# A change to a kernel

A Trainium2 kernel in raw Bass. Each change is traced through the code before it is run; then its result is given, and at the end why.

## The inputs

From the reference program:

~~~python
D_MODEL = 1024
BATCH = 1
SEQ = 1024
DEPTH = 1
CTX_LEN = 256
GRID_W = 64
N_MOD = 6
D_FF = 4 * D_MODEL
CHUNK = 64
NORM_EPS = 1e-6
HY_C = D_MODEL // 4
HY_ORDER = 2
HY_SHORT = 3
HY_EMB = 33
HY_FH = 64
HY_DECAY_TARGET = 1e-2
HY_FAST_PCT = 0.3
HY_SLOW_PCT = 1.5
GLA_H = 4
GLA_VW = 3 * D_MODEL // 8
GLA_KW = GLA_VW // 2
GLA_DK = GLA_KW // GLA_H
GLA_DV = GLA_VW // GLA_H
GLA_RANK = 16
GLA_TAU = 16.0
GDN_H = 4
GDN_W = 3 * D_MODEL // 8
GDN_D = GDN_W // GDN_H
GDN_SHORT = 7
D_MIX = HY_C + GLA_VW + GDN_W
HY_IN = 3 * HY_C
GLA_IN = 2 * GLA_KW + 2 * GLA_VW + 2 * GLA_RANK
GDN_IN = 4 * GDN_W + 4 * GDN_H
IN_SIZES = (HY_IN, GLA_IN, GDN_IN)
N_IN = HY_IN + GLA_IN + GDN_IN
F32 = jnp.float32
DEPTH_2 = 2
ATT_HEADS = 8
ATT_KV_HEADS = 2
ATT_HEAD_DIM = 64
ATT_WIDTH = ATT_HEADS * ATT_HEAD_DIM
KV_WIDTH = ATT_KV_HEADS * ATT_HEAD_DIM
WINDOW = 128
BLOCK = 128
ROPE_BASE = 10000.0
M_HEADS = 4
M_HEAD_DIM = 128
M_WIDTH = M_HEADS * M_HEAD_DIM
CONV_K = 5
CHUNK_2 = 128
N_DIR = 2
def setup_inputs(seed=0):
    out = dict(first_inputs(seed))
    for name, value in second_inputs(seed + 1).items():
        if name != "x":
            out[name + "_2"] = value
    return out
def setup_inputs(seed=0):
    import zlib
    import numpy as np
    out = dict(_drawn_inputs(seed))
    spreads = {}
    factors = {'hy_conv_b': 2.907,
     'hy_sin_freq': 2.827,
     'gla_b_a': 8.0,
     'gla_norm_g': 4.985,
     'gdn_norm_g': 4.729,
     'b_ada_2': 6.131,
     'norm_g_2': 8.0,
     'conv_b_2': 64.0,
     'sink_2': 8.0,
     'head_g_2': 8.0,
     'final_g_2': 8.17}
    for name, (base, spread) in spreads.items():
        noise = np.random.default_rng([zlib.crc32(name.encode()), seed]).standard_normal(out[name].shape)
        drawn = base * np.exp(spread * noise) if base else spread * noise
        out[name] = __import__('jax').numpy.asarray(drawn.astype(out[name].dtype))
    for name, factor in factors.items():
        out[name] = (out[name] * factor).astype(out[name].dtype)
    return out
~~~

## The kernel

This version passes the check below. Parts that the changes do not touch are left out, as marked.

~~~python
import math
from contextlib import ExitStack
import numpy as np
import concourse.bass as bass
from concourse import mybir
F32 = mybir.dt.float32
I32 = mybir.dt.int32
ALU = mybir.AluOpType
ACT = mybir.ActivationFunctionType
AXX = mybir.AxisListType.X
T, TC, TT = 1024, 256, 1280
D = 1024
NEG = -1.0e30
BLKS = [(0, 512), (512, 512), (1024, 256)]
ENGINES = ("pe", "act", "dve", "pool", "sp")
class Item:
    __slots__ = ("eng", "fn", "after", "need", "val", "lane")
    def __init__(self, eng, fn, after, lane=None):
        self.eng, self.fn, self.after, self.lane = eng, fn, after, lane
        self.need, self.val = False, 0
class Calls:
    def matmul(self, *a, **k):
        return lambda e: e.matmul(*a, **k)
    def transpose(self, *a, **k):
        return lambda e: e.transpose(*a, **k)
    def activation(self, *a, **k):
        return lambda e: e.activation(*a, **k)
    def tensor_copy(self, *a, **k):
        return lambda e: e.tensor_copy(*a, **k)
    def tensor_tensor(self, *a, **k):
        return lambda e: e.tensor_tensor(*a, **k)
    def tensor_scalar(self, *a, **k):
        return lambda e: e.tensor_scalar(*a, **k)
    def scalar_tensor_tensor(self, *a, **k):
        return lambda e: e.scalar_tensor_tensor(*a, **k)
    def tensor_reduce(self, *a, **k):
        return lambda e: e.tensor_reduce(*a, **k)
    def tensor_tensor_scan(self, *a, **k):
        return lambda e: e.tensor_tensor_scan(*a, **k)
    def copy_predicated(self, *a, **k):
        return lambda e: e.copy_predicated(*a, **k)
    def reciprocal(self, *a, **k):
        return lambda e: e.reciprocal(*a, **k)
    def memset(self, *a, **k):
        return lambda e: e.memset(*a, **k)
    def dma_start(self, *a, **k):
        return lambda e: e.dma_start(*a, **k)
CALLS = Calls()
class Prog:
    def __init__(self, nc, ctx):
        self.nc, self.ctx = nc, ctx
        self.q = {e: [] for e in ENGINES}
        self.sem = {e: ctx.enter_context(nc.semaphore(f"s_{e}")) for e in ENGINES if e != "sp"}
        self.lanes = {}
        self.fence = {e: [] for e in ENGINES}
        self.outs = []
    def add(self, eng, fn, after, lane=None):
        flat = []
        for a in after:
            if isinstance(a, (list, tuple)):
                flat += [x for x in a if x is not None]
            elif a is not None:
                flat.append(a)
        flat += self.fence[eng]
        self.fence[eng] = []
        it = Item(eng, fn(CALLS), flat, lane)
        for a in flat:
            a.need = True
        self.q[eng].append(it)
        return it
    def pe(self, fn, *after):
        return self.add("pe", fn, after)
    def act(self, fn, *after):
        return self.add("act", fn, after + tuple(self.q["act"][-1:]))
    def dve(self, fn, *after):
        return self.add("dve", fn, after + tuple(x for x in self.q["dve"][-1:]))
    def pool(self, fn, *after):
        return self.add("pool", fn, after + tuple(self.q["pool"][-1:]))
    def dma(self, lane, fn, *after, eng="sp"):
        if lane not in self.lanes:
            self.lanes[lane] = [self.ctx.enter_context(self.nc.semaphore(f"l_{lane}")), 0]
        it = self.add(eng, fn, after, lane)
        self.lanes[lane][1] += 16
        it.val = self.lanes[lane][1]
        return it
    def barrier(self):
        last = []
        for e in ENGINES:
            comp = [x for x in self.q[e] if x.lane is None]
            last += comp[-1:]
        last += [x for x in self.pending if x is not None]
        self.pending = []
        for e in ENGINES:
            if e != "sp":
                self.fence[e] = self.fence[e] + last
    pending = []
    def emit(self, block):
        for e in ENGINES:
            n = 0
            for it in self.q[e]:
                if it.lane is None and it.need:
                    n += 1
                    it.val = n
        def run(e, eng):
            seen = {}
            for it in self.q[e]:
                for a in it.after:
                    key = ("lane", a.lane) if a.lane is not None else a.eng
                    if seen.get(key, 0) >= a.val:
                        continue
                    seen[key] = a.val
                    sem = self.lanes[a.lane][0] if a.lane is not None else self.sem[a.eng]
                    eng.wait_ge(sem, a.val)
                ins = it.fn(eng)
                if it.lane is not None:
                    ins.then_inc(self.lanes[it.lane][0], 16)
                elif it.need:
                    ins.then_inc(self.sem[e], 1)
            if e == "sp":
                for a in self.outs:
                    eng.wait_ge(self.lanes[a.lane][0], a.val)
        block.tensor(lambda eng: run("pe", eng))
        block.scalar(lambda eng: run("act", eng))
        block.vector(lambda eng: run("dve", eng))
        block.gpsimd(lambda eng: run("pool", eng))
        block.sync(lambda eng: run("sp", eng))
class Slot:
    def __init__(self, ap, lane=None):
        self.ap, self.free, self.lane, self.held = ap, [], lane, False
    def take(self):
        assert not self.held, "taken twice"
        self.held = True
        f, self.free = self.free, []
        return f
    def give(self, *toks):
        assert self.held
        self.held = False
        self.free = [t for t in toks if t is not None]
class Ring:
    def __init__(self, slots):
        self.slots, self.n = slots, 0
    def next(self):
        s = self.slots[self.n % len(self.slots)]
        self.n += 1
        return s, s.take()
def interleave(gens):
    gens = list(gens)
    while gens:
        for g in list(gens):
            try:
                next(g)
            except StopIteration:
                gens.remove(g)
def constants():
    c = {}
    f = np.float32
    c["c_ident"] = np.eye(128, dtype=f)
    sel = np.zeros((128, 8, 128), f)
    for d in range(2):
        for h in range(4):
            sel[32 * d + h, 4 * d + h, :] = 1.0
    c["c_sel"] = sel.reshape(128, 1024)
    rst = np.ones((128, 2, TT), f)
    rst[:, 0, 0::128] = 0.0
    rst[:, 1, 127::128] = 0.0
    c["c_rst"] = rst.reshape(128, 2 * TT)
    j, i = np.meshgrid(np.arange(128), np.arange(128), indexing="ij")
    mt = np.zeros((128, 2, 128), f)
    mt[:, 0] = np.where(i >= j, 0.0, NEG)
    mt[:, 1] = np.where(i <= j, 0.0, NEG)
    c["c_mt"] = mt.reshape(128, 256)
    lv = np.zeros((128, 2, 7, 128), f)
    for n in range(7):
        s = 1 << n
        same = (i // (2 * s)) == (j // (2 * s))
        lv[:, 0, n] = same & (j % (2 * s) < s) & (i % (2 * s) >= s)
        lv[:, 1, n] = same & (j % (2 * s) >= s) & (i % (2 * s) < s)
    c["c_lv"] = lv.reshape(128, 2 * 7 * 128)
    pm = np.zeros((128, 2, 4, 128), np.int32)
    pm[:, 0] = (i >= j)[:, None, :]
    pm[:, 1] = (i <= j)[:, None, :]
    c["c_pm"] = pm.reshape(128, 1024)
    sg = np.ones((128, 1), f)
    sg[64:] = -1.0
    c["c_sgn"] = sg
    q = np.arange(128)[:, None]
    k = np.arange(384)[None, :] - 128
    c["c_wm"] = np.where(np.abs(q - k) <= 128, 0.0, NEG).astype(f)
    inv = (10000.0 ** (-np.arange(0, 32, 2, dtype=f) / f(32))).astype(f)
    row = np.repeat(np.arange(T // 64), 64).astype(f)
    col = np.tile(np.arange(64), T // 64).astype(f)
    cos = np.zeros((128, T), f)
    sin = np.zeros((128, T), f)
    rt = np.zeros((128, 128), f)
    for p in range(128):
        dd = p % 64
        pos = row if dd < 32 else col
        ang = (pos * inv[dd % 16]).astype(f)
        cos[p], sin[p] = np.cos(ang), np.sin(ang)
        if dd % 32 < 16:
            rt[p + 16, p] = -1.0
        else:
            rt[p - 16, p] = 1.0
    c["c_cos"], c["c_sin"], c["c_rot"] = cos, sin, rt
    tt = np.linspace(0.0, 1.0, T, dtype=f)[:, None]
    fr = np.linspace(1e-4, 15, 16, dtype=f)
    w = (f(2 * math.pi) * np.arange(T, dtype=f) / f(T)).astype(f)
    ang = (w[:, None] * fr[None, :]).astype(f)
    z = np.concatenate([tt, np.cos(ang), -np.sin(ang)], axis=-1).astype(f)
    c["c_z"] = np.ascontiguousarray(z.T)
    deltas = np.abs(np.linspace(math.log(1e-2) / 1.5, math.log(1e-2) / 0.3, 256, dtype=f))
    dec = np.exp((-tt * deltas[None, :]).astype(f)).astype(f)
    perm = np.concatenate([np.arange(0, T, 2), np.arange(1, T, 2)])
    c["c_dec"] = np.ascontiguousarray(dec[perm])
    kk = np.arange(512)[None, :].astype(np.float64)
    tm = np.zeros((4, 512, 512))
    for e in range(2):
        t = (2 * np.arange(512) + e)[:, None].astype(np.float64)
        a = math.pi * (2 * kk + 1) * t / 2048.0
        tm[2 * e], tm[2 * e + 1] = np.cos(a), np.sin(a)
    c["c_dft"] = tm.astype(f)
    c["c_idft"] = (tm.transpose(0, 2, 1) / 1024.0).astype(f)
    return {k: np.ascontiguousarray(v) for k, v in c.items()}
SMALL_ROWS = {
    0: [("b_mod", 48), ("norm1_g", 8), ("norm2_g", 8), ("final_norm_g", 8), ("hy_conv_b", 6), ("c", 8),
        ("c_ctx", 8), ("c_2", 8), ("c_ctx_2", 8)],
    1: [("b_ada_2", 48), ("norm_g_2", 16), ("conv_b_2", 16), ("final_g_2", 8)],
    2: [("hy_conv_w", 18), ("conv_w_2", 80)],
    3: [("gdn_conv_w", 63)],
}
def build(nc, A, out):
    ctx = ExitStack()
    with ctx:
        P = Prog(nc, ctx)
        P.pending = []
        emit_all(nc, ctx, P, A, out)
        with nc.Block() as block:
            P.emit(block)
class Arena:
    def __init__(self, t, lo, hi):
        self.t, self.lo, self.hi, self.at = t, lo, hi, lo
    def reset(self, at=None):
        self.at = self.lo if at is None else at
    def get(self, *dims, parts=128, dt=F32):
        n = int(np.prod(dims))
        assert self.at + n <= self.hi, ("arena", self.at, n, self.hi)
        ap = self.t[0:parts, self.at:self.at + n]
        self.at += n
        if dt is not F32:
            ap = ap.bitcast(dt)
        if len(dims) == 2:
            ap = ap.rearrange("p (a b) -> p a b", a=dims[0])
        elif len(dims) == 3:
            ap = ap.rearrange("p (a b c) -> p a b c", a=dims[0], b=dims[1])
        return ap
def emit_all(nc, ctx, P, A, out):
    pe, act, dve, pool = P.pe, P.act, P.dve, P.pool
    total = 52800
    big = ctx.enter_context(nc.sbuf_tensor("big", [128, total], F32))
    psum = [ctx.enter_context(nc.psum_tensor(f"ps{i}", [128, 512], F32)) for i in range(8)]
    PSL = [Slot(p) for p in psum]
    xs = nc.dram_tensor("xs_scratch", [128, 8, TT], F32, kind="Internal").ap()
    hs = nc.dram_tensor("hs_scratch", [128, 8, TT], F32, kind="Internal").ap()
    CON = Arena(big, 0, 5900)
    ringm = Arena(big, 5900, 5900 + 4 * 2048)
    M0 = 14092
    R1 = Arena(big, total - 10240, total)
    CAT = Arena(big, M0, M0 + 10240)
    BR = Arena(big, M0 + 10240, total - 10240)
    W = Ring([Slot(ringm.get(2048), lane=f"w{i}") for i in range(4)])
    def wload(src, kt, n, parts=128):
        s, free = W.next()
        view = s.ap[0:parts, 0:kt * n].rearrange("p (k n) -> p k n", k=kt)
        tok = P.dma(s.lane, lambda e: e.dma_start(view, src), *free)
        return s, view, tok
    def wcols(w, c0, n, kt=8):
        return w.rearrange("(k p) n -> p k n", p=128)[:, 0:kt, c0:c0 + n]
    def load(lane, dst, src, *after):
        return P.dma(lane, lambda e: e.dma_start(dst, src), *after, eng="pool")
    def store_late(lane, dst, src, *after):
        return P.dma(lane, lambda e: e.dma_start(dst, src), *after, eng="pool")
    def store(lane, dst, src, *after):
        it = P.dma(lane, lambda e: e.dma_start(dst, src), *after, eng="pool")
        P.pending.append(it)
        return it
# ... lines 286 to 318 left out
    def col(name, j, n=1):
        k, r = offs[name]
        return vec[k][:, r + j:r + j + n]
# ... lines 322 to 329 left out
        def turn(j, bk, cp):
            for m in range(2):
                t = pe(lambda e: e.transpose(bk.ap[:, 256 + 2 * m:258 + 2 * m], modrow[:, 128 * m:128 * m + 128],
                                             ident[0:2, 0:2]), cp)
            pv = bk.ap[:, 256:260].rearrange("p (m c) -> p m c", c=2)
            bb = bias[:, j:j + 2].unsqueeze(2).to_broadcast([128, 2, 2])
            bk.give(dve(lambda e: e.tensor_tensor(dst[:, j:j + 2, :], pv, bb, ALU.add), t))
            return t
# ... lines 338 to 357 left out
    def ada(l, gap):
        return modulation(A["w_ada_2"][l], 1, 0, 24, col("b_ada_2", 24 * l, 24), adac[:, l, :, :], (7,), gap)
    XT = BR.get(8, TT)
# ... lines 361 to 389 left out
    def norm_cols(g, gi, sc_x, sh_x, sc_c=None, sh_c=None):
        gc = col(g, gi, 8)
        dve(lambda e: e.scalar_tensor_tensor(nA[:, 0, :], sc_x, 1.0, gc, ALU.add, ALU.mult))
        dve(lambda e: e.tensor_copy(nB[:, 0, :], sh_x))
        if sc_c is not None:
            dve(lambda e: e.scalar_tensor_tensor(nA[:, 1, :], sc_c, 1.0, gc, ALU.add, ALU.mult))
            dve(lambda e: e.tensor_copy(nB[:, 1, :], sh_c))
        return P.q["dve"][-1]
# ... lines 398 to 425 left out
    def m6(i, k=0):
        return modc[:, 8 * i:8 * i + 8, k]
# ... lines 428 to 436 left out
    def load_hT(dst, blks=BLKS):
        P.hT = dst
        P.hx = [load(f"hsl{i}", dst[:, :, t0:t0 + n], hs[:, :, t0:t0 + n]) for i, (t0, n) in enumerate(blks)]
    def hx(t):
        return P.hx[min(t // 512, 2)] if P.hx else None
# ... lines 442 to 490 left out
    def softplus(y, t, e1, engine_out=None):
        a = act(lambda e: e.activation(t, y, ACT.Abs), P.q["dve"][-1])
        a = act(lambda e: e.activation(e1, t, ACT.Exp, scale=-1.0), a)
        a = act(lambda e: e.activation(e1, e1, ACT.Ln, bias=1.0))
        return dve(lambda e: e.scalar_tensor_tensor(y, y, 0.0, e1, ALU.max, ALU.add), a)
    def bc(c4, n):
        return c4.unsqueeze(2).to_broadcast([c4.shape[0], c4.shape[1], n])
    def h4(ap, n):
        return ap.rearrange("p (h x) -> p h x", x=n)
    def region(a, b):
        return Arena(big, a, b)
    OFF = {"hy": 0, "gla": 768, "gdn": 768 + 1184}
    def conv_channels(w, c0, ntile, taps, seg, wcol, bcol, zring, outs, fn=None, blks=BLKS, banks=(0, 1, 2, 3)):
        pad = taps // 2
        rows = T // seg
        wl = rows * (seg + 2 * pad)
        state = {}
        def sink(m, t0, n, b, tok):
# ... lines 509 to 522 left out
            if t0 == blks[-1][0]:
# ... lines 524 to 542 left out
                zs.give(last)
                if fn is not None:
                    nn = TT if c_on else T
                    last = act(lambda e: e.activation(dst[:, 0:nn], dst[:, 0:nn], fn), last)
                state["fin"] = (fin, (m, last))
            return ev
        proj_cm(w, c0, ntile, sink, blks=blks, banks=banks)
        state["fin"][0](*state["fin"][1])
    def tr4(pieces, dst, pr, after, parts=128, eng="act"):
        b, bf = pr.next()
        for i, p in enumerate(pieces):
            k = p.shape[0]
            m = p.shape[1]
            last = pe(lambda e, i=i, p=p, k=k, m=m: e.transpose(b.ap[0:m, 128 * i:128 * i + k], p, ident[0:k, 0:k]),
                      after, bf)
        return b, last
    def gdn():
# ... lines 560 to 568 left out
        CX = region(CON.at, CON.hi)
# ... lines 570 to 619 left out
        def branch(base, dsttm):
            def outs(m):
                s, f = cr.next()
                def fin(m, tok):
                    ts = []
                    for t0 in (0, 4, 8):
                        k = min(4, 10 - t0)
                        b, last = tr4([s.ap[:, 128 * (t0 + i):128 * (t0 + i) + 128] for i in range(k)], None, pr, tok)
                        o = dsttm[:, t0:t0 + k, 128 * m:128 * m + 128]
                        ev = dve(lambda e, o=o, b=b, k=k: e.tensor_copy(
                            o, b.ap[:, 0:128 * k].rearrange("p (t c) -> p t c", t=k)), last)
                        b.give(ev)
                    s.give(last)
                return s.ap, f, fin
            conv_channels(w, c0 + 128 * base, 3, 7, 64, lambda m, tap: vec[gw][:, gr + tap * 9 + base + m:
                          gr + tap * 9 + base + m + 1], None, zr, outs, fn=ACT.Silu)
        def normalize(tm, dstT, scale):
            for t in range(10):
# ... lines 638 to 663 left out
        def gsink(t, c, n, b, tok):
            return act(lambda e: e.activation(gate[:, t, c:c + n], b[:, 0:n], ACT.Silu), tok)
# ... lines 666 to 678 left out
        RW = region(ringm.lo, ringm.hi)
# ... lines 680 to 683 left out
        def scan(d, par_, ar):
            DT, LT, C = ar.get(512), ar.get(512), ar.get(512)
            X, XT_, M1 = ar.get(512), ar.get(512), ar.get(512)
            qe, vn = ar.get(512)[0:96, :], ar.get(384)
            S = Sd[d]
            pr = Ring([PSL[4 * d + 2 * par_ + i] for i in range(2)])
            tail = None
            for place in range(par_, 10, 2):
# ... lines 692 to 709 left out
                if lat:
                    a2 = act(lambda e, b=b: e.activation(qe, b.ap[0:96, :], ACT.Exp), tail)
                    qed = pool(lambda e: e.tensor_tensor(h4(qe, 128), h4(qe, 128), qT[:, :, ts], ALU.mult), a2)
                    rel.append(a2)
                b.give(*rel)
# ... lines 715 to 722 left out
                for n in range(7):
                    s = 1 << n
                    def half(ap, k, s=s):
                        return ap.rearrange("p (n k s) -> p n k s", k=2, s=s)[:, :, k, :]
                    def part(ap, s=s):
                        return ap.rearrange("p (n s) -> p n s", s=s)
                    cm = pool(lambda e, n=n: e.tensor_tensor(
                        h4(C, 128), h4(LT, 128), lv[:, d, n, :].unsqueeze(1).to_broadcast([128, 4, 128]), ALU.mult),
                        ltok, lvt, mdone)
# ... lines 732 to 768 left out
                ke, nw = M1[:, 0:384], LT[0:96, :]
                k1 = pool(lambda e: e.tensor_tensor(h4(ke, 96), h4(ktm[:, c, :], 96),
                                                    bc(egc[:, c, 4 * d:4 * d + 4], 96), ALU.mult), t2)
                b, bf = pr.next()
# ... lines 773 to 785 left out
                kd = X[:, 0:384]
                kdt = pool(lambda e: e.tensor_tensor(h4(kd, 96), h4(ktm[:, c, :], 96),
                                                     bc(kdE[:, c, 4 * d:4 * d + 4], 96), ALU.mult), mdone)
                yield
# ... lines 790 to 834 left out
        def late(g, k):
            for _ in range(k):
                yield
            for _ in g:
                yield
        g4 = [scan(d, q, ScanAr([RW, H1, C2, B1])) for q in range(2) for d in range(2)]
        interleave(g4[0:2] + [late(g, 9) for g in g4[2:4]])
        for s in wsl:
            s.give(*(P.q[e][-1] for e in ("pe", "act", "dve", "pool")))
        P.barrier()
        head_out(oacc, gate, "gdn_norm_g", 4, 96, cat, region(H1.lo + 1792 + 3072, H1.hi), CX)
    class ScanAr:
        def __init__(self, ars):
            self.ars = ars
        def get(self, n):
            for a in self.ars:
                if a.at + n <= a.hi:
                    return a.get(n)
            raise AssertionError("no room")
# ... lines 854 to 877 left out
    def gla():
# ... lines 879 to 884 left out
        CX = region(CON.at, CON.hi)
# ... lines 886 to 922 left out
        def vsink(t, c, n, b, tok):
            return dve(lambda e: e.tensor_copy(vtm[:, t, c:c + n], b[:, 0:n]), tok)
        proj_tm(w, c0 + 384, 384, vsink, range(10))
        def gsink(t, c, n, b, tok):
            return act(lambda e: e.activation(gate[:, t, c:c + n], b[:, 0:n], ACT.Silu), tok)
# ... lines 928 to 936 left out
        def scan(d):
# ... lines 938 to 947 left out
            def gate_in(c):
                b, bf = pr.next()
                for h in range(4):
                    t = pe(lambda e: e.matmul(b.ap[0:48, 128 * h:128 * h + 128], wa[:, d, 48 * h:48 * h + 48],
                                              aT[d][:, 128 * c:128 * c + 128], start=True, stop=True), bf, pl)
                y = dve(lambda e: e.tensor_tensor(h4(la, 128), h4(b.ap[0:48, :], 128),
                                                  bc(nba[:, d, :], 128), ALU.add), t, pl)
                b.give(y)
                return y
            def exp_in(y):
                act(lambda e: e.activation(e1, la, ACT.Abs), y)
                act(lambda e: e.activation(e1, e1, ACT.Exp, scale=-1.0))
# ... lines 960 to 963 left out
            for place, c in enumerate(order):
# ... lines 965 to 979 left out
                yn = gate_in(order[place + 1]) if place < 9 else None
                kdd = pool(lambda e: e.tensor_tensor(h4(kd, 128), h4(e2, 128), kT[:, :, ts], ALU.mult), a2,
                           fin_pe)
                yield
# ... lines 984 to 995 left out
                if lat:
                    a3 = act(lambda e: e.activation(qs, bb, ACT.Exp))
                    q1 = pool(lambda e: e.tensor_tensor(h4(qs, 128), h4(qs, 128), qT[:, :, ts], ALU.mult), a3)
                    b5 = bb.rearrange("p (h f x) -> p (h f) x", h=4, f=2)
                    mid = b5[:, :, 31:32].to_broadcast([48, 8, 64])
# ... lines 1001 to 1004 left out
                    a4 = act(lambda e: e.activation(qd, qd, ACT.Exp))
                    pool(lambda e: e.tensor_tensor(h4(kk, 128), h4(kk, 128), kT[:, :, ts], ALU.mult), a4)
                    q2 = pool(lambda e: e.tensor_tensor(h4(qd, 128), h4(qd, 128), qT[:, :, ts], ALU.mult), a4)
                    yield
                    ab, af = pr.next()
# ... lines 1010 to 1020 left out
                    a5 = act(lambda e: e.activation(k4[:, :, kh], k4[:, :, kh], ACT.Exp))
                    pool(lambda e: e.tensor_tensor(q4[:, :, qh], q4[:, :, qh],
                                                   qT[:, :, 128 * c + qh.start:128 * c + qh.stop], ALU.mult), a5)
                    q3 = pool(lambda e: e.tensor_tensor(k4[:, :, kh], k4[:, :, kh],
                                                        kT[:, :, 128 * c + kh.start:128 * c + kh.stop], ALU.mult))
                    yield
# ... lines 1027 to 1054 left out
        def vectors():
            yield from modulation(A["w_mod"][0], 0, 16, 48, col("b_mod", 0, 48), modc, (3,), 1)
            yield from ada(0, 1)
# ... lines 1058 to 1060 left out
    def CXS(CX, d):
        return big[:, total - 10240 + 3072 + 1024 + 384 * d:total - 10240 + 3072 + 1024 + 384 * (d + 1)]
    def hyena():
# ... lines 1064 to 1076 left out
        def outs(m):
            s, f = cr.next()
            def fin(m, tok):
                sv = s.ap.rearrange("p (t two) -> p two t", two=2)
                for par in range(2):
                    b, last = tr4([sv[:, par, 128 * i:128 * i + 128] for i in range(4)], None, pr, tok)
                    ev = act(lambda e, b=b, par=par: e.activation(
                        u[:, 4 * par:4 * par + 4, 128 * m:128 * m + 128],
                        b.ap[:, :].rearrange("p (t c) -> p t c", t=4), ACT.Copy), last)
                    b.give(ev)
                s.give(last)
            return s.ap, f, fin
        conv_channels(w, 0, 6, 3, 64, lambda m, tap: vec[hw][:, hr + tap * 6 + m:hr + tap * 6 + m + 1],
                      lambda m: col("hy_conv_b", m, 1), zr, outs, fn=None, blks=BLKS[0:2])
        P.barrier()
        P.hT_live = False
        B1.at = mark
        CX = region(CON.at, CON.hi)
# ... lines 1095 to 1106 left out
        MAGIC = 12582912.0
# ... lines 1108 to 1155 left out
        def mat(name, n):
            return wload(A[name][n].rearrange("(k p) n -> p k n", p=128), 4, 512)
# ... lines 1158 to 1184 left out
        HF = [H1.get(4, 512) for _ in range(4)]
# ... lines 1186 to 1188 left out
        Y = [B1.get(4, 256) for _ in range(4)]
        Z = [B1.get(4, 256) for _ in range(4)]
# ... lines 1191 to 1195 left out
        for o in range(2):
            ready = dft(y, y, 256, Y, ready, banks)
            H = [x[:, :, 256 * o:256 * o + 256] for x in HF]
            for q in range(2):
                ar, ai, hr_, hi = Y[2 * q], Y[2 * q + 1], H[2 * q], H[2 * q + 1]
                zr_, zi = Z[2 * q], Z[2 * q + 1]
                dve(lambda e: e.tensor_tensor(zr_, ar, hr_, ALU.mult), ready)
                p1 = pool(lambda e: e.tensor_tensor(tmp, ai, hi, ALU.mult), ready, P.q["dve"][-2])
                dve(lambda e: e.tensor_tensor(zi, ar, hi, ALU.mult))
                p2 = pool(lambda e: e.tensor_tensor(tmp2, ai, hr_, ALU.mult))
                dve(lambda e: e.tensor_tensor(zr_, zr_, tmp, ALU.subtract), p1)
                dve(lambda e: e.tensor_tensor(zi, zi, tmp2, ALU.add), p2)
# ... lines 1208 to 1255 left out
    def restore_xT():
        BR.reset()
        x = BR.get(8, TT)
        it = load("xsl", x, xs)
        P.fence["dve"] = P.fence["dve"] + [it]
        P.fence["act"] = P.fence["act"] + [it]
        return x
    def mlp(XT):
# ... lines 1264 to 1287 left out
        for g in range(8):
            s, sf = hr.next()
            for half in range(2):
                ws, wv, tok = wload(wcols(w1, 512 * g + 256 * half, 256), 8, 256)
                for m in range(2):
                    for (t0, n) in BLKS[0:2]:
# ... lines 1294 to 1300 left out
                        b.give(r1)
                        done = pool(lambda e: e.tensor_tensor(
                            s.ap[:, 2 * half + m, t0:t0 + n], s.ap[:, 2 * half + m, t0:t0 + n],
                            s.ap[:, 2 * half + m, t0:t0 + n], ALU.mult), r1)
# ... lines 1305 to 1310 left out
    def block1_end():
        CATV = CAT.t[:, M0:M0 + 8 * T].rearrange("p (a b) -> p a b", a=8)
        XT = restore_xT()
# ... lines 1314 to 1326 left out
    def mlstm(l, XT):
# ... lines 1328 to 1332 left out
        CX = region(CON.at, CON.hi)
        vtm = C1.get(10, 4 * 129)
        U = C1.get(TT)
        colm, AB, par = CX.get(10, 4, 8), CX.get(8, 10), CX.get(2)
        B1.reset(B1.lo + 10240)
        G, I, Bc, M, t1 = B1.get(TT), B1.get(TT), B1.get(TT), B1.get(TT), B1.get(TT)
        MP, EN, BL = CX.get(10), CX.get(10), CX.get(10)
# ... lines 1340 to 1349 left out
        F = G[0:64, :]
# ... lines 1351 to 1371 left out
        H = slice(0, 64)
# ... lines 1373 to 1407 left out
        def outs(m):
            dst = (qT if m < 4 else kT)[:, m % 4, :]
            def fin(m, tok):
                if m < 4:
                    return
                for t0 in (0, 4, 8):
                    k = min(4, 10 - t0)
                    b, last = tr4([dst[:, 128 * (t0 + i):128 * (t0 + i) + 128] for i in range(k)], None, pt, tok)
                    o = ktm[:, t0:t0 + k, 128 * (m - 4):128 * (m - 4) + 128]
                    ev = dve(lambda e: e.tensor_copy(o, b.ap[:, 0:128 * k].rearrange("p (t c) -> p t c", t=k)), last)
                    b.give(ev)
            return dst, None, fin
        conv_channels(w, C2["mq"], 8, 5, T, lambda m, tap: vec[cw][:, cwr + 40 * l + 8 * tap + m:
                      cwr + 40 * l + 8 * tap + m + 1], lambda m: col("conv_b_2", 8 * l + m, 1), zr, outs,
                      fn=ACT.Silu)
        columns(pt)
        v5 = vtm.rearrange("p t (h x) -> p t h x", h=4)
        dve(lambda e: e.memset(v5[:, :, :, 128:129].rearrange("p t h x -> p (t h) x"), 1.0))
        def vsink(t, c, n, b, tok):
            o = v5[:, t, c // 128:c // 128 + 2, 0:128]
            return dve(lambda e: e.tensor_copy(o, b[:, 0:n].rearrange("p (h x) -> p h x", h=2)), tok)
# ... lines 1429 to 1435 left out
        def scan(d):
# ... lines 1437 to 1442 left out
            for c in order:
                want = c < 8 or not last_layer
                ts = slice(128 * c, 128 * c + 128)
                cc = lambda g, h, c=c: colm[:, c, g, 4 * d + h:4 * d + h + 1]
                wvd = pool(lambda e: e.tensor_tensor(h4(wv, 129), v5[:, c, :, :],
                                                     bc(colm[:, c, 3, 4 * d:4 * d + 4], 129), ALU.mult), pe_last)
                if want:
# ... lines 1450 to 1527 left out
        def osink(t, c, n, b, tok):
            s, sf = tr.next()
            a = act(lambda e: e.activation(s.ap, b[:, 0:n], ACT.Sigmoid), tok, sf)
            y = pool(lambda e: e.tensor_tensor(hacc[:, t, c:c + n], hacc[:, t, c:c + n], s.ap, ALU.mult), a)
            s.give(y)
            return a
        proj_tm(w, C2["mo"], 512, osink, lat_tiles)
        pl = P.q["pool"][-1]
        for t in lat_tiles:
            dve(lambda e: e.tensor_tensor(sq, hacc[:, t, :], hacc[:, t, :], ALU.mult), pl)
# ... lines 1538 to 1549 left out
        def turn():
            s, y, t, c = late.pop(0)
            b2, last = tr4([s.ap[:, 0:128], s.ap[:, 128:256]], None, pt, y)
            s.give(last)
            o = catm[:, c // 128:c // 128 + 2, 128 * t:128 * t + 128]
            b2.give(dve(lambda e: e.tensor_copy(o, b2.ap[:, 0:256].rearrange("p (m t) -> p m t", m=2)), last))
        def zsink(t, c, n, b, tok):
            s, sf = tr.next()
            a = act(lambda e: e.activation(s.ap, b[:, 0:n], ACT.Silu), tok, sf)
            y = pool(lambda e: e.tensor_tensor(s.ap, hacc[:, t, c:c + n], s.ap, ALU.mult), a, nd)
            late.append((s, y, t, c))
            if len(late) > 2:
                turn()
            return a
# ... lines 1564 to 1567 left out
    def attention(l):
# ... lines 1569 to 1576 left out
        CX = region(CON.at, CON.hi)
# ... lines 1578 to 1585 left out
        def rope_sink(dst, t0, n, b, tok):
# ... lines 1587 to 1594 left out
            b2.give(rs)
            m = pool(lambda e: e.tensor_tensor(s.ap, s.ap, cos[:, t0:t0 + n], ALU.mult), r, a, cl)
            f = dve(lambda e: e.tensor_tensor(dst, s.ap, u.ap, ALU.add), m)
            s.give(f)
# ... lines 1599 to 1622 left out
        def vsink(t, c, n, b, tok):
            return act(lambda e: e.activation(vtm[:, t, :], b[:, 0:n], ACT.Copy), tok)
# ... lines 1625 to 1637 left out
        NB = {n: [] if n >= 8 else [k for k in (n - 1, n, n + 1) if 0 <= k < 8] for n in blocks}
# ... lines 1639 to 1662 left out
        def largest(n, g, S, ev2):
            lo = 384 if n >= 8 else (128 if n == 0 else 0)
            mx, nm, es = (st[:, g, 4 * i:4 * i + 4] for i in (0, 1, 3))
            dve(lambda e: e.tensor_reduce(mx, S.ap[:, :, lo:640], AXX, ALU.max), ev2)
            dve(lambda e: e.tensor_tensor(mx, mx, snk[:, 4 * g:4 * g + 4], ALU.max), cl)
            dve(lambda e: e.tensor_scalar(nm, mx, -1.0, None, ALU.mult))
            dd = dve(lambda e: e.tensor_tensor(es, snk[:, 4 * g:4 * g + 4], mx, ALU.subtract))
            return dd
        def exponentials(n, g, S, dd):
            lo = 384 if n >= 8 else (128 if n == 0 else 0)
            nm, sm, es = (st[:, g, 4 * i:4 * i + 4] for i in (1, 2, 3))
            exs = []
            for h in range(4):
                exs.append(act(lambda e: e.activation(S.ap[:, h, lo:640], S.ap[:, h, lo:640], ACT.Exp,
                                                      bias=nm[:, h:h + 1], accum_out=sm[:, h:h + 1]), dd))
            ea = act(lambda e: e.activation(es, es, ACT.Exp))
            return S, exs, ea
# ... lines 1680 to 1683 left out
            def pv(h, p, evs):
                hd = 4 * g + h
                for i, (slot, k) in enumerate(kt):
                    t = pe(lambda e: e.matmul(o_.ap[:, 64 * hd:64 * hd + 64], p.ap[:, 128 * i:128 * i + 128],
                                              vtm[:, k, 64 * g:64 * g + 64], start=(i == 0),
                                              stop=(i == len(kt) - 1)), evs, of)
                p.give(t)
                return t
# ... lines 1692 to 1719 left out
        def gates(n):
            for i in range(2):
                b, bf = sb_.next()
                wv, tok = zs[i][1], zs[i][2]
                for k in range(8):
                    t = pe(lambda e: e.matmul(b.ap[:, 0:256], hv_[:, k, 128 * n:128 * n + 128], wv[:, k, :],
                                              start=(k == 0), stop=(k == 7)), tok, bf)
                a = act(lambda e: e.activation(zg[:, 256 * i:256 * i + 256], b.ap[:, 0:256], ACT.Silu), t,
                        state["zg"])
                b.give(a)
            return a, t
        def finish(n, a):
            m = dve(lambda e: e.tensor_tensor(og, og, zg, ALU.mult), a)
            state["zg"] = m
            b, last = tr4([og[:, 128 * i:128 * i + 128] for i in range(4)], None, tb, m)
            state["og"] = last
            ev = act(lambda e: e.activation(cata[:, :, 128 * n:128 * n + 128],
                                            b.ap[:, :].rearrange("p (m t) -> p m t", m=4), ACT.Copy), last)
            b.give(ev)
# ... lines 1739 to 1755 left out
    def block2(XT):
# ... lines 1757 to 1759 left out
        for l in range(2):
# ... lines 1761 to 1769 left out
            XT = restore_xT()
            CATV = CAT.t[:, M0:M0 + 8 * TT].rearrange("p (a b) -> p a b", a=8)
# ... lines 1772 to 1777 left out
        for t in range(8):
            s, sf = st.next()
            evs = []
            for half in range(2):
# ... lines 1782 to 1788 left out
                evs.append(ev)
            it = P.dma(s.lane, lambda e: e.dma_start(out[0, 128 * t:128 * t + 128, :], s.ap), *evs, eng="pool")
            s.give(it)
            P.outs = [x for x in P.outs if x.lane != s.lane] + [it]
# ... lines 1793 to 1795 left out
    XT = block1_end()
    block2(XT)
_OUTS = [((1, 1024, 1024), "float32")]
def kernel(**inputs):
# ... lines 1800 to 1806 left out
    A = {}
    for name, a in arrays.items():
        A[name.removeprefix("in_")] = nc.dram_tensor(name, a.shape, _mybir.dt.from_np(a.dtype), kind="ExternalInput").ap()
    o = nc.dram_tensor("out_0", _OUTS[0][0], F32, kind="ExternalOutput").ap()
# ... lines 1811 to 1814 left out
~~~

## The check

Each version is built for the chip and then run in the instruction-level simulator with its race detector on. The run must end, and the outputs must be finite and agree with the reference within bounds. A version can fail by a data race, a semaphore race, a deadlock, NaN or inf, wrong values, a read of memory that it has not written, or a refusal by the build. The simulator fills memory that was never written with NaN and refuses most reads of bytes that still belong to an earlier tile. The race detector takes semaphore waits and drains, with what follows from them, as order. Queue order serves between TensorE's matmuls and transposes, except in the row-tile case below; on another engine it does not order a compute instruction's write after an earlier compute instruction's read, whatever the distance. It also counts as data races, when nothing orders them, two engines on one PSUM bank and 32-partition quadrant, reads included; two matmuls from different row tiles of one tiling mode into one bank and quadrant; and two Pool instructions in which different Q7 cores both read or both write the same 16 partitions, the cores being counted from each operand's start partition. A wait on an engine's compute instruction covers its earlier compute instructions. Most reads of SBUF or PSUM bytes last written under another tensor's name are refused, padding included.

## Change 1, to the kernel above

~~~diff
--- before.py
+++ after.py
@@ -73,7 +73,7 @@
     def act(self, fn, *after):
         return self.add("act", fn, after + tuple(self.q["act"][-1:]))
     def dve(self, fn, *after):
-        return self.add("dve", fn, after + tuple(x for x in self.q["dve"][-1:]))
+        return self.add("dve", fn, after)
     def pool(self, fn, *after):
         return self.add("pool", fn, after + tuple(self.q["pool"][-1:]))
     def dma(self, lane, fn, *after, eng="sp"):
~~~

### Trace

1. The diff has one hunk, in `Prog.dve`. The old line appended `tuple(x for x in self.q["dve"][-1:])`, the previous item of the DVE queue, to `after`. The new line passes `after` alone. No buffer, bank, shape or index changes. What changes is the set of waits on semaphore `s_dve` issued by the vector queue, and which DVE items have `need` set. `act` and `pool` keep their chaining.

2. How waits arise. In `add`, every item in `flat` gets `need = True`. In `emit`, each needed item with no lane gets a counter value, and `run` issues `eng.wait_ge(sem, a.val)` when `seen` is below it. Before the change, DVE item k waited for item k-1: values 1, 2, 3 and so on, one wait per instruction. After the change, a DVE item waits on the DVE only if its caller names a DVE token or a fence supplies one.

3. Are there DVE pairs that name no token and depend on each other? `norm_cols`: `dve(lambda e: e.scalar_tensor_tensor(nA[:, 0, :], sc_x, ...))` then `tensor_copy(nB[:, 0, :], sh_x)`. These write different buffers, so this pair closes by itself.

4. `largest(n, g, S, ev2)`: the first call writes `mx` by `tensor_reduce` with `ev2`. The second reads and writes `mx` with `cl` only. `cl` is a constants load token by its use beside `cos`, and its definition is left out. The third, `tensor_scalar(nm, mx, -1.0, None, ALU.mult)`, has no token at all. It reads `mx` directly after the `tensor_tensor` writes it, in the same 4 columns. The fourth reads `mx` too. No wait stands between them.

5. Could DVE queue order serve? The Trainium skill's VectorE page says the DRAIN after each op does not make a same-engine read-after-write safe, and that a stale `[P,1]` statistic was measured with no semaphore. The check takes waits and drains as order, with queue order serving only between TensorE instructions. So `nm` from `mx` is an unordered read after write on one engine.

6. An earlier place: `hyena`, loop `for o in range(2)`, q = 0. `dve(... zr_, ar, hr_, mult, ready)` writes `zr_`. Then `p1 = pool(..., ready, P.q["dve"][-2])`, where `[-2]` is the item before the `zr_` multiply. Then `dve(... zi, ar, hi, mult)`, with no token. Then `dve(... zr_, zr_, tmp, subtract, p1)` reads `zr_`. Does `p1` carry the `zr_` write? It waits on the item before it, so no. Nothing printed orders the subtract after the multiply: p1's wait covers the Pool and the DVE item at `[-2]` only. The pair is one instruction apart. The following `zi` add waits on `p2`, which chains to p1 and likewise carries no wait on the `zi` multiply. This is a second race, on 1 KiB rows of `Z`.

7. Does `p1` lose order in the other direction? At q = 1, the Pool write of `tmp` waits on `P.q["dve"][-2]`, which is the item before q = 1's first multiply. If no left-out line intervenes, that is q = 0's last `zi` add. The wait on a DVE item covers earlier ones, and so the read of `tmp` is covered.

8. `softplus`: the activation takes `P.q["dve"][-1]`, whose completion covers earlier DVE items, and the last `scalar_tensor_tensor` waits on `a`. That helper closes: the write of `y` by DVE precedes the Abs activation, which precedes `a`.

9. Do fences rescue any of this? `barrier` puts `last` in `self.fence[e]`, and `add` consumes it on the first item after it, `self.fence[eng] = []`. So one DVE item per barrier gets a wait. Pairs inside a phase, as in steps 4 and 6, get none.

10. Does another fault come first, such as a deadlock or a semaphore race? Removing waits adds no cycle. `s_dve` is incremented only by the vector queue, and values are recounted over needed items, so waits stay satisfiable. Are increments from the DVE still in order? The Trainium skill calls the ScalarE and VectorE queues strict FIFO, so value n is met by the n-th needed item. Build rules on operands are unaffected.

11. Could wrong values or NaN show before a race is reported? Stale data would be a consequence of the same missing order, and the race detector names the pair of accesses. Early code in the lines left out (`normalize`, `modulation`, `rms`) may meet it sooner, but those cannot be judged from print. The printed pairs at steps 4 and 6 are on every schedule, since no wait exists.

12. Weighing: the unordered read-after-write on `mx` in `largest` and on `zr_` in `hyena` are certain, with no closing line. The forecast is a data race on SBUF between two vector instructions.

Verdict before the run: it fails with a data race (chance of passing: 2 in 100).

### Result

The version failed with a data race.

~~~text
RaceCondition: Single-core race (core 0)
READ(big) without proper synchronization with prior op WRITE(big) which is DVE instruction #65, but this READ is only synchronized with DVE instructions through #64.
Prior Instruction I-18840 : DVE TensorScalarPtr wait:S[s_act]>=80 out=[dt.float32@big_set+17164:[[52800, 128], [1, 1280]]] in=[dt.float32@big_set+17164:[[52800, 128], [1, 1280]], 0, dt.float32@big_set+19724:[[52800, 128], [1, 1280]]] op0=AluOpType.max reverse0=False op1=AluOpType.add reverse1=False apply_transpose=False is_tensor_scalar_addr=False is_scalar_tensor_tensor=True is_tensor_tensor_scan=False negate_second_output=False 
Current Instruction I-18841 : DVE TensorScalarPtr out=[dt.float32@big_set+17164:[[52800, 64], [1, 1280]]] in=[dt.float32@big_set+17164:[[52800, 64], [1, 1280]], dt.float32@big_set+5683:[[52800, 64], [1, 1]], -1] op0=AluOpType.mult reverse0=False op1=AluOpType.mult reverse1=False apply_transpose=False is_tensor_scalar_addr=False is_scalar_tensor_tensor=False is_tensor_tensor_scan=False negate_second_output=False  update:S[s_dve]++1
~~~

## Why change 1 failed

Another version passed the same check. Against the failing version:

~~~diff
--- before.py
+++ after.py
@@ -73,9 +73,9 @@
     def act(self, fn, *after):
         return self.add("act", fn, after + tuple(self.q["act"][-1:]))
     def dve(self, fn, *after):
-        return self.add("dve", fn, after)
+        return self.add("dve", fn, after + tuple(x for x in self.q["dve"][-1:]))
     def pool(self, fn, *after):
-        return self.add("pool", fn, after + tuple(self.q["pool"][-1:]))
+        return self.add("pool", fn, after)
     def dma(self, lane, fn, *after, eng="sp"):
         if lane not in self.lanes:
             self.lanes[lane] = [self.ctx.enter_context(self.nc.semaphore(f"l_{lane}")), 0]
~~~

The message names a vector write and the next vector instruction, which reads it. The write, with `op0=AluOpType.max` and `op1=AluOpType.add`, has the form of the last line of `softplus`, `scalar_tensor_tensor(y, y, 0.0, e1, ALU.max, ALU.add)`. The caller is not printed; a gate computation in `gdn` is likely. The read, I-18841, is a `mult`, `mult` over 64 partitions of the same 1280 columns at `big_set+17164`.

I-18840 waits on `s_act` only and prints no increment, and I-18841 prints no wait at all. The DVE is therefore synchronized through #64, one short of #65.

Cause: `return self.add("dve", fn, after)` no longer adds the previous DVE item. The deciding rule is the stated check: between compute instructions of one engine, queue order serves only for TensorE's matmuls and transposes, except in the row-tile case. The repair restores `self.q["dve"][-1:]`, which gives a real wait on a completion. Its `pool` line plays no part in the cure.

On a chip, the Trainium skill's VectorE page says the DRAIN does not make a same-engine read-after-write safe. Its measured cases are a `[P,1]` statistic and the tail of a just-written tile. The reported read starts at the head of 1280 columns, so its own staleness is unsettled. The back-to-back four-column `mx` operations in `largest` lie much closer to the measured hazard, so harm is likely there (not run).

The trace in hindsight. The forecast was right. Steps 2 and 5 decided it: fences apart, the chain was the only DVE-to-DVE wait for callers that name no token, and the VectorE queue gives no credit. Step 8 is true inside `softplus` ("That helper closes") but stops at its returned write, which has the form of the reported one; the reading caller is left out. Step 11 left room for an earlier, unseen pair. The result settles that a wait-free adjacent pair is reported before any wrong value. The pairs on `mx` (step 4) and `zr_` (step 6) were not reached. The passing version has neither fault, since its DVE chain covers both. Step 7 rested on no left-out line intervening.

To carry over. When a helper that adds an implicit wait on the previous DVE item is stripped, look for adjacent vector calls where one writes and the next reads without naming a token, including the value a helper function leaves for its caller.
